# A change to a kernel

A Trainium2 kernel in raw Bass. Each change is traced through the code before it is run; then its result is given, and at the end why.

## The inputs

From the reference program:

~~~python
D_MODEL = 1024
BATCH = 1
SEQ = 512
DEPTH = 1
POOL_WINDOWS = (2, 4, 8, 16)
POOL_GROUPS = len(POOL_WINDOWS)
POOL_GROUP_DIM = D_MODEL // 16
POOL_WIDTH = POOL_GROUPS * POOL_GROUP_DIM
ATTN_PATTERNS = ((128, 1), (512, 4), (2048, 16))
N_ATTN_GROUPS = len(ATTN_PATTERNS)
HEAD_DIM = 64
HEADS_PER_GROUP = 4
N_ATTN_HEADS = N_ATTN_GROUPS * HEADS_PER_GROUP
ATTN_WIDTH = N_ATTN_HEADS * HEAD_DIM
ATTN_OUT_WIDTH = HEADS_PER_GROUP * HEAD_DIM
ROPE_THETA = 10000.0
BLOCK = 128
N_BRANCHES = 2
IN_WIDTH = POOL_WIDTH + 3 * ATTN_WIDTH + N_BRANCHES * D_MODEL
D_FF = ((8 * D_MODEL // 3 + 255) // 256) * 256
N_MOD = 9
EPS = 1e-6
DEPTH_2 = 2
N_MIXERS = 2
N_CONV_LAYERS = (DEPTH_2 + N_MIXERS - 1) // N_MIXERS
N_ATTN_LAYERS = DEPTH_2 // N_MIXERS
CONV_WIDTH = 3
N_HEADS = 16
KV_LATENT = 128
N_IDX_HEADS = 8
IDX_DIM = 64
TOPK_MAX = 256
Q_BLOCK = 128
ATTN_IN_WIDTH = N_HEADS * KV_LATENT + KV_LATENT + N_IDX_HEADS * IDX_DIM + IDX_DIM + N_IDX_HEADS
N_BUCKETS = 32
def setup_inputs(seed=0):
    out = dict(first_inputs(seed))
    for name, value in second_inputs(seed + 1).items():
        if name != "x":
            out[name + "_2"] = value
    return out
def setup_inputs(seed=0):
    import zlib
    import numpy as np
    out = dict(_drawn_inputs(seed))
    spreads = {}
    factors = {'g_norm_ffn1': 4.297,
     'g_norm_mix': 4.205,
     'pool_scale': 2.729,
     'g_norm_ffn2': 4.483,
     'kv_norm_g_2': 8.0,
     'kidx_ln_g_2': 8.0,
     'kidx_ln_b_2': 8.0,
     'router_bg_2': 6.78,
     'router_be_2': 8.0}
    for name, (base, spread) in spreads.items():
        noise = np.random.default_rng([zlib.crc32(name.encode()), seed]).standard_normal(out[name].shape)
        drawn = base * np.exp(spread * noise) if base else spread * noise
        out[name] = __import__('jax').numpy.asarray(drawn.astype(out[name].dtype))
    for name, factor in factors.items():
        out[name] = (out[name] * factor).astype(out[name].dtype)
    return out
~~~

## The kernel

This version passes the check below. Parts that the changes do not touch are left out, as marked.

~~~python
from contextlib import ExitStack
import numpy as np
import concourse.bass as bass
from concourse import mybir
F32 = mybir.dt.float32
I32 = mybir.dt.int32
U32 = mybir.dt.uint32
F32R = mybir.dt.float32r
ALU = mybir.AluOpType
ACT = mybir.ActivationFunctionType
AXX = mybir.AxisListType.X
P = 128
SEQ = 512
# ... lines 14 to 18 left out
HEAD = 64
# ... lines 20 to 22 left out
CLASSES = 4
# ... lines 24 to 29 left out
IDX_DIM = 64
LATENT = 128
HEADS2 = 16
TOPK = SEQ // 4
BUCKETS = 32
# ... lines 35 to 46 left out
ADA_FIRST = 8
# ... lines 48 to 54 left out
for _name, _n in (("b_ada", 72), ("g_ffn1", 8), ("g_mix", 8), ("g_ffn2", 8), ("g_final", 8), ("c", 8),
                  ("pool_scale", 2), ("conv_k", 24), ("ln1_g", 16), ("ln1_b", 16), ("ln2_g", 16), ("ln2_b", 16)):
    PC[_name] = _at
    _at += _n
N_PARAM = _at
# ... lines 60 to 70 stand in the diff
    q = np.arange(P)[None, :]
    def put(name, a):
        c[:a.shape[0], CC[name]:CC[name] + a.shape[1]] = a
    put("ident", (p == q).astype(np.float32))
    put("causal", np.where(q <= p, 0.0, NEG))
# ... lines 76 to 88 stand in the diff
    for k in range(CLASSES):
        d = k + CLASSES * p - s
        c[:, CC["band"] + k * SEQ:CC["band"] + (k + 1) * SEQ] = np.where((d >= 0) & (d <= 128), 0.0, NEG)
    t = np.arange(SEQ)
    for tile in range(2):
        for half in range(2):
            w = 2 ** (1 + 2 * tile + half)
            at = CC["recip"] + tile * SEQ
            c[64 * half:64 * half + 64, at:at + SEQ] = (np.float32(1) / np.minimum(t + 1, w).astype(np.float32))[None]
    inv = np.float32(10000.0) ** (-np.arange(0, HEAD, 2, dtype=np.float32) / np.float32(HEAD))
    c[:, CC["invf"]] = np.tile(inv, P // 32)
    dist = np.maximum(SEQ - 1 - np.arange(640), 0)
    large = 16 + (np.log(np.maximum(dist, 1).astype(np.float32) / np.float32(16)) / np.float32(np.log(8.0))
                  * np.float32(16)).astype(np.int32)
    bucket = np.where(dist < 16, dist, np.minimum(large, BUCKETS - 1))
    put("bucket", (np.arange(BUCKETS)[:, None] == bucket[None, :]).astype(np.float32))
# ... lines 105 to 107 left out
        self.eng, self.sem, self.n = eng, sem, 0
# ... lines 109 to 113 left out
def build(nc, A, out):
    with ExitStack() as ctx:
# ... lines 116 to 118 left out
        def sem(name):
            if name not in _sems:
                _sems[name] = ctx.enter_context(nc.semaphore(name))
            return _sems[name]
# ... lines 123 to 130 left out
        keep = sb("keep", [P, N_KEEP])
# ... lines 132 to 153 left out
        with nc.sbuf_tensor("arena", [P, 28544], F32) as arena, nc.sbuf_tensor("ring", [P, RING, CHUNK], F32) as ring:
# ... lines 155 to 157 left out
        bank = [ctx.enter_context(nc.psum_tensor(f"bank{i}", [P, 512], F32)) for i in range(8)]
        ident = keep[:, CC["ident"]:CC["ident"] + P]
        causal = keep[:, CC["causal"]:CC["causal"] + P]
        before = keep[:, CC["before"]:CC["before"] + P]
        counting = keep[:, CC["count"]:CC["count"] + 2 * MAX_TURNS]
# ... lines 163 to 168 stand in the diff
            v = arena[:, at:at + n]
            if len(shape) == 2:
                v = v.rearrange("p (a b) -> p a b", a=shape[0])
            if len(shape) == 3:
                v = v.rearrange("p (a b c) -> p a b c", a=shape[0], b=shape[1])
            return v
        def rounded(at, a, b):
            assert at + a * b <= 28544
            return parts[:, at:at + a * b].rearrange("p (a b) -> p a b", a=a)
# ... lines 178 to 183 left out
        G = area(0, FT, SEQ)
# ... lines 185 to 197 left out
        Q = area(0, 6, SEQ)
        K = area(3072, 6, SEQ)
# ... lines 200 to 206 left out
        PRC = area(12384, 2, SEQ)
        PD = area(13408, 2, SEQ)
        GT = area(14432, 16, SEQ)
        cosT = area(22624, SEQ)
# ... lines 211 to 217 stand in the diff
        RT = area(26208, 2, SEQ)
        RT2 = area(9216, SEQ)
        AC_MIX = area(27232, 2, 2, 256)
        TB = area(26624, 3, SEQ)
# ... lines 222 to 292 left out
        def tail_banks(t):
            at = (6, 0, 2, 4)[t]
            return bank[at], bank[at + 1]
# ... lines 296 to 318 left out
        def ada_chunks(n):
            for _ in range(n):
                a = first["ada"]
                if a < ADA_FIRST:
                    stream_a.append((flat(A["w_ada"], 2 * (a % 4), 2, D * (1 - a // 4), D), 2, D, "ada_mm", a + 1))
                else:
                    stream_a.append((tall(A["w_ada"], 256 * a, 256), KT, 256, "ada_step", steps_before(a) + 8))
# ... lines 326 to 329 left out
        def ffn_stream(i):
            first[f"ffn{i}"] = len(stream_a)
            w = A[f"w_ffn{i + 1}_in"]
# ... lines 333 to 337 left out
            outs(stream_a, f"ffn{i}_out", A[f"w_ffn{i + 1}_out"], FT)
# ... lines 339 to 341 left out
        for c, n in [(7, 4)] + [(c, 6 + 2 * c) for c in range(7)] + [(8, MIX), (9, MIX)]\
                + [(10 + g, MIX + 2 + 2 * g) for g in range(8)]:
            mix_at[c] = len(stream_a)
            stream_a.append((tall(A["w_in"], 256 * c, 256), KT, 256, "mix_tile", n))
# ... lines 346 to 349 left out
        stream_a.append((flat(A["w_pool_branch"], 0, 2, 0, 1024), 2, 1024, "merge_ab", 8))
        stream_a.append((flat(A["w_attn_branch"], 0, 2, 0, 1024), 2, 1024, "merge_ab", 8))
        outs(stream_a, "mix_out", A["w_out"], KT)
        ffn_stream(1)
        first["conv"] = len(stream_a)
        for j in range(4):
            for which, at in enumerate((1024, 2048, 0)):
                stream_a.append((tall(A["conv_w_in"], at + 256 * j, 256), KT, 256,
                                 ("conv_c", "conv_h", "conv_b")[which], 2 * j + 2))
        outs(stream_a, "conv_out", A["conv_w_out"], KT)
        first["dsa"] = 0
        latent_index = [(tall(A["attn_w_in"], HEADS2 * LATENT, LATENT), 0, LATENT),
                        (tall(A["attn_w_in"], HEADS2 * LATENT + LATENT + IDX_HEADS * IDX_DIM, 72), LATENT, LATENT + 72)]
        stream_b.append((latent_index, KT, LATENT + 72, "kv_mm", TT))
        for n in range(2):
            stream_b.append((tall(A["attn_w_in"], (HEADS2 + 1) * LATENT + 256 * n, 256), KT, 256, "qi_mm", 2 * n + 2))
        for c in range(8):
            stream_b.append((tall(A["attn_w_in"], 256 * c, 256), KT, 256, "dsa_q", 2 * c + 2))
        outs(stream_b, "dsa_out", A["attn_w_out"], HEADS2)
# ... lines 369 to 464 left out
        ATT = dict(mm=16, s=16, max=16, e=16, ri=16, p=16, tp=8, pt=8, pv=16, y=8)
# ... lines 466 to 473 left out
        def _(sp):
            def load(which, n):
                src, nk, cols, _, _ = streams[which][n]
                slot = slots[which][n]
                if isinstance(src, list):
                    for piece, c0, c1 in src:
                        sp.dma_start(wview(slot, nk, cols)[:, :, c0:c1], piece).then_inc(sem(f"w_{slot}"), 16)
                    return
                sp.dma_start(wview(slot, nk, cols), src).then_inc(sem(f"w_{slot}"), 16)
            def rows_of(layer, j, e):
                w = ("exp_w1", "exp_w3", "exp_w2")[j]
                one = A[w][layer, e:e + 1] if isinstance(e, int) else A[w][layer, bass.ds(e, 1)]
                return one.rearrange("a (p k) n -> p (a k) n", p=P)
            def matrix(layer, j, i, e):
                dst = W13[i][:, j].rearrange("p (k n) -> p k n", k=KT) if j < 2 else W2[i]
                sp.dma_start(dst, rows_of(layer, j, e)).then_inc(sem(f"w_e{3 * i + j}"), 16)
# ... lines 490 to 492 left out
            for n in range(len(stream_a)):
                if n == 2:
                    sp.dma_start(xtok, A["x"].rearrange("a (t p) d -> p (a t) d", p=P)).then_inc(sem("x_in"), 16)
# ... lines 496 to 546 left out
        def _(pool):
# ... lines 548 to 552 left out
            pool.dma_start(posi, A["positions"][0].partition_broadcast(P)).then_inc(sem("rows"), 16)
            pool.wait_ge(sem("ffn_a"), 2)
            for l in range(2):
                pool.dma_start(rw[:, l, :, 0:GROUPS], A["router_wg"][l].rearrange("(k p) n -> p k n", p=P))\
                    .then_inc(sem("rows"), 16)
                pool.dma_start(rw[:, l, :, GROUPS:72], A["router_we"][l].rearrange("(k p) n -> p k n", p=P))\
                    .then_inc(sem("rows"), 16)
                pool.dma_start(rbias[:, l, 0:GROUPS], A["router_bg"][l].partition_broadcast(P)).then_inc(sem("rows"), 16)
                pool.dma_start(rbias[:, l, GROUPS:72], A["router_be"][l].partition_broadcast(P)).then_inc(sem("rows"), 16)
            pool.dma_start(kvg[:], A["kv_norm_g"][0].partition_broadcast(P)).then_inc(sem("rows"), 16)
            pool.dma_start(lng[:], A["kidx_ln_g"][0].partition_broadcast(P)).then_inc(sem("rows"), 16)
            pool.dma_start(lnb[:], A["kidx_ln_b"][0].partition_broadcast(P)).then_inc(sem("rows"), 16)
            pool.wait_ge(sem("side_out"), 1)
            pool.dma_start(lnrows.rearrange("v (k p) -> (v k) p", p=P), LROW[0:64]).then_inc(sem("ln_vectors"), 16)
            pool.wait_ge(sem("ln_vectors"), 16)
# ... lines 568 to 575 stand in the diff
                           .rearrange("p (a b) -> p a b", a=2)).then_inc(mixc, 16)
            st.did(pool.memset(wpool, 0.0))
            st.wait()
            for g in range(4):
                r = 64 * (g % 2)
                pool.dma_start(wpool[r:r + 64, g // 2, r:r + 64], A["w_pool"][g]).then_inc(sem("wpool"), 16)
            st.did(pool.memset(PB[:, :, 0:16], 0.0))
# ... lines 583 to 589 stand in the diff
            st.wait()
            st.did(pool.tensor_tensor(PS4[:, :, N], PS2[:, :, N], PS2[:, :, 14:526], ALU.add))
            st.wait()
            st.did(pool.tensor_tensor(PD[0:64, 0], PS2[0:64, 0, N], PRC[0:64, 0], ALU.mult))
            st.wait()
# ... lines 595 to 605 left out
            for layer in range(2):
# ... lines 607 to 617 left out
                        pool.dma_start(ROWS[:, v], lnrows[row].partition_broadcast(P)).then_inc(sem("ln_vectors"), 16)
                else:
                    pool.wait_ge(sem("mv"), 8)
                    pool.dma_start(ROW2, lnrows[4].partition_broadcast(P)).then_inc(sem("ln_vectors"), 16)
                    pool.dma_start(BKT[0:BUCKETS], A["consts"][0:BUCKETS, CC["bucket"]:CC["bucket"] + 640])\
                        .then_inc(sem("bias_dma"), 16)
                    pool.dma_start(RB[0:BUCKETS], A["rel_bias"]).then_inc(sem("bias_dma"), 16)
# ... lines 625 to 631 left out
                    pool.wait_ge(sem("ln_vectors"), 48)
# ... lines 633 to 637 left out
                    pool.dma_start(ROW2, lnrows[6].partition_broadcast(P)).then_inc(sem("ln_vectors"), 16)
                    pool.wait_ge(sem("ln_vectors"), 64)
# ... lines 640 to 642 left out
        def _(act):
            st = Steps(act, sem("act_step"))
            A_ = nc.scalar.activation
            act.dma_start(par[:], A["params"]).then_inc(sem("par"), 16)
            act.dma_start(keep[:], A["consts"][:, 0:N_KEEP]).then_inc(sem("keep"), 16)
            def evac(dst, src, s):
                A_(dst, src, ACT.Copy).then_inc(sem(s), 1)
# ... lines 650 to 658 left out
            def weights_high(i, j=None, more=0):
# ... lines 660 to 665 left out
                A_(buf, ring[:, slots[which][n], 0:nk * cols], ACT.Copy).then_inc(sem("w_high"), 1)
            def tile_high(dst, src):
                A_(dst, src, ACT.Copy).then_inc(sem("t_high"), 1)
            def out_high(name, kts, rhs, dst, ready, norm_no=None):
                n = 2 * -(-kts // 4)
                for q in range(n):
# ... lines 672 to 675 left out
                    if kts > KT or q < n // 2:
# ... lines 677 to 679 left out
                        for k in range(k0, min(k0 + 4, kts)):
                            if q < n // 2:
                                ready(k)
                            tile_high(dst[0][:, out_slot(name, q) + k - k0], rhs(k))
# ... lines 684 to 691 left out
            def norm(i, shift, split=False):
# ... lines 693 to 699 left out
                A_(small[:, 48:52], bank[0][:, 0:4] if i else small[:, 60:64], ACT.Sqrt, scale=1.0 / D,
# ... lines 701 to 724 left out
            def ffn(i):
                a, silu, base, s0 = sem("ffn_a"), sem("ffn_silu"), FT * i, split_at[f"ffn{i}"]
                def tile(j, r):
                    act.wait_ge(a, j + (base + 1))
                    dst = G[:, j] if isinstance(j, int) else G[:, bass.ds(j, 1)].rearrange("p a s -> p (a s)")
                    A_(dst, bank[2 * (r % 2)][:], ACT.Silu).then_inc(silu, 1)
# ... lines 731 to 752 left out
            def lifted(j, t):
                act.wait_ge(sem("lt"), 8 * j + 2 * t + 1)
                for k in range(4):
                    A_(U[:, k, P * t:P * t + P], turned_banks(j, t)[0][:, P * k:P * k + P], ACT.Identity,
                       scale=ln_col(j, "g", k), bias=ln_col(j, "b", k)).then_inc(sem("u_low"), 1)
# ... lines 758 to 760 left out
            def normal(t):
                act.wait_ge(sem("nmr"), t + 1)
                A_(HT[:, t, 0:512], tail_banks(t)[0][:], ACT.Identity, scale=RS[:, t:t + 1], bias=NMR[:, t:t + 1])\
                    .then_inc(sem("xn_act"), 1)
            def rounded_rows(t):
                act.wait_ge(sem("u_high"), 16 + 4 * t + 4)
                act.wait_ge(sem("u_low"), 16 + 4 * t + 4)
                A_(UQ[0][:, :, P * t:P * t + P], U[:, :, P * t:P * t + P], ACT.Copy).then_inc(sem("t_high"), 1)
# ... lines 769 to 794 left out
            def moe(l):
                A_(ONES, ones[:], ACT.Copy, scale=float(EXPERTS)).then_inc(sem("moe_ge"), 1)
                A_(NUMBER, counting[:, 0:EXPERTS], ACT.Copy, scale=1.0 / (P * EXPERTS)).then_inc(sem("moe_ge"), 1)
                A_(BEFORE, before, ACT.Copy, scale=float(EXPERTS)).then_inc(sem("moe_ge"), 1)
# ... lines 799 to 802 left out
                def residual_back(t):
                    act.wait_ge(sem("xt_low"), 5 * l + t + 1 + (t == 3))
                    act.wait_ge(sem("resid_tp"), 4 * l + t + 1)
                    for h in range(2):
                        x = A_(HT[:, t, 512 * h:512 * h + 512], bank[RESID_BANKS[t][h]][:], ACT.Copy)
# ... lines 808 to 814 left out
                act.wait_ge(sem("ln_vectors"), 32)
# ... lines 816 to 819 left out
                def rows_low(i):
                    act.wait_ge(sem("turn_xtp"), i * 2 + 1)
                    for k in range(4):
                        x = A_(XW[:, k], bank[2][:, P * k:P * k + P], ACT.Identity, scale=gpart[:, l, k:k + 1],
                               bias=gpart[:, 2 + l, k:k + 1])
                    x.then_inc(sem("turn_xw"), 1)
                def spread_back(i):
                    act.wait_ge(sem("turn_oht"), i + 1)
                    A_(WL, bank[3][:, 0:1], ACT.Copy).then_inc(sem("turn_wl"), 1)
# ... lines 829 to 836 left out
                def weighted(i):
                    act.wait_ge(sem("turn_wl"), i + 1)
                    for h in range(2):
                        act.wait_ge(sem("turn_y"), i * 2 + (h + 1))
                        A_(YH[:, h], bank[4 + h][:], ACT.Copy, scale=WL).then_inc(sem("turn_yh"), 1)
# ... lines 842 to 858 left out
                    one_turn(i, True)
                one_turn(n, False)
            norm(0, lambda k: mod[:, k:k + 1], True)
            act.wait_ge(sem("side_tp"), 1)
            evac(LROW[0:64], bank[7][0:64, 64:64 + P], "side_out")
# ... lines 864 to 876 stand in the diff
                    evac(PB[:, m - 4, 16:528], src, "mix_evac")
                elif m < 12:
                    act.wait_ge(sem("tables"), 2)
                    evac(Q[:, m - 6], src, "mix_evac")
                elif m < 18:
                    evac(K[:, m - 12], src, "mix_evac")
                else:
                    evac(V[:, 1:3, m - 18], src.rearrange("p (g n) -> p g n", g=2), "mix_evac")
# ... lines 885 to 887 left out
            for k in range(2):
                act.wait_ge(sem("yp_mm"), k + 1)
                A_(YP[:, k], bank[6 + k][:], ACT.Copy, scale=col("pool_scale", k)).then_inc(sem("yp"), 1)
            def branch_gate(g):
                act.wait_ge(sem("mix_tile"), MIX + g + 1)
                A_(GT[:, g], bank[7][:], ACT.Sigmoid).then_inc(sem("mix_evac"), 1)
# ... lines 894 to 899 left out
            def scaled(p):
                for s in range(2):
                    u = 2 * p + s
                    act.wait_ge(sem("att_ri"), u + 1)
                    A_(S1[:, u % 4], S1[:, u % 4], ACT.Copy, scale=small[:, 32 + u:33 + u]).then_inc(sem("att_p"), 1)
            def turned(p):
                act.wait_ge(sem("att_tp"), p + 1)
                act.wait_ge(sem("att_pv"), 2 * p)
                for s in range(2):
                    st.did(A_(PT1[:, s, 0:512], bank[4 + s][:], ACT.Copy))
                A_(PT1[:, :, 512:768], bank[6][:].rearrange("p (s n) -> p s n", s=2), ACT.Copy).then_inc(sem("att_pt"), 1)
# ... lines 911 to 964 left out
            def query(h):
                act.wait_ge(sem("dsa_q"), h + 1)
                A_(Q2[:, h], query_bank(h)[:], ACT.Copy, scale=-LATENT ** -0.5).then_inc(sem("q2"), 1)
# ... lines 968 to 974 left out
            for qb in range(1, TT):
                for h in range(IDX_HEADS):
# ... lines 977 to 979 left out
                    A_(IR[:, m % 2, 0:(qb + 1) * P], bank[m % 4][:, 0:(qb + 1) * P], ACT.Relu,
                       scale=IDX_DIM ** -0.5).then_inc(sem("idx_relu"), 1)
# ... lines 982 to 987 left out
            for i in range(len(units) + 3):
                if i < len(units):
                    n = (units[i][0] + 1) * P
                    act.wait_ge(sem("att_max"), ATT["max"] + i + 1)
                    A_(S2[:, i % 4, 0:n], S2[:, i % 4, 0:n], ACT.Exp, scale=-1.0, bias=DS[:, i:i + 1],
                       accum_out=DS[:, 64 + i:65 + i]).then_inc(sem("att_e"), 1)
                if 0 <= i - 1 < len(units):
# ... lines 995 to 997 left out
                    A_(S2[:, u % 4, 0:n], S2[:, u % 4, 0:n], ACT.Copy, scale=DS[:, 128 + u:129 + u])\
                        .then_inc(sem("att_p"), 1)
                if i >= 3:
                    u = i - 3
                    n = (units[u][0] + 1) * P
                    if u % 2 == 0:
# ... lines 1004 to 1006 left out
                        A_(probs(u), bank[2][:, 0:n].rearrange("p (j q) -> p j q", q=P), ACT.Copy)\
# ... lines 1008 to 1017 left out
        def _(dve):
# ... lines 1019 to 1025 left out
            def ada(n, a, r, more=0, buf=AC):
                landed(dve, "a", n, more)
                if not isinstance(a, int) or a > ADA_FIRST:
                    dve.wait_ge(sem("ada_step"), steps_before(a))
# ... lines 1030 to 1037 left out
                            dve.wait_ge(sem("ada_step"), steps_before(a) + k)
                        i = STT(out=acc, in0=w[:, k], scalar=csil[:, k:k + 1], in1=acc, op0=ALU.mult, op1=ALU.add)
                    i.then_inc(sem("ada_step"), 1)
                dve.wait_ge(sem("ada_step"), steps_before(a) + KT)
                TTn(pair_[:, 0], pair_[:, 0], pair_[:, 1], ALU.add).then_inc(sem("ada_step"), 1)
                dve.wait_ge(sem("ada_step"), steps_before(a) + KT + 1)
                nc.vector.transpose(pair_[:, 1], pair_[:, 0]).then_inc(sem("ada_step"), 1)
                dve.wait_ge(sem("ada_step"), steps_before(a) + KT + 2)
                at = a * 8 - 8 * ADA_FIRST
                dst = ada_part[:, at:at + 8] if isinstance(a, int) else ada_part[:, bass.ds(at, 8)]
                nc.vector.tensor_reduce(dst, pair_[:, 1].rearrange("p (c q) -> p c q", q=32), AXX, ALU.add)\
                    .then_inc(sem("ada_step"), 1)
# ... lines 1050 to 1067 left out
            def tile_low(m, pair, at, src):
                dve.wait_ge(sem("t_high"), m + 1)
                TTn(pair[1][:, at], src, pair[0][:, at].bitcast(F32), ALU.subtract).then_inc(sem("t_low"), 1)
# ... lines 1071 to 1116 left out
            def ffn(i):
                b, g, silu, base, s0 = sem("ffn_b"), sem("ffn_g"), sem("ffn_silu"), FT * i, split_at[f"ffn{i}"]
                def tile(j, r):
                    dve.wait_ge(silu, j + (base + 1))
                    dve.wait_ge(b, j + (base + 1))
                    dst = G[:, j] if isinstance(j, int) else G[:, bass.ds(j, 1)].rearrange("p a s -> p (a s)")
                    TTn(dst, bank[2 * (r % 2) + 1][:], dst, ALU.mult).then_inc(g, 1)
# ... lines 1124 to 1165 left out
            def deep_add(j, t, half, src):
                n = 4 * j + (4 + t if half else t) + 1
                h = HT[:, t, 512 * half:512 * half + 512]
                STT(out=h, in0=h, scalar=ALPHA, in1=src, op0=ALU.mult, op1=ALU.add).then_inc(sem("ht"), 1)
# ... lines 1170 to 1193 left out
                    dve.wait_ge(sem("ln_vectors"), 96)
# ... lines 1195 to 1230 left out
            def angles():
                dve.wait_ge(sem("rows"), 16 * 12)
                ang, k1, turn = TB[:, 0], TB[:, 1], TB[:, 2]
# ... lines 1234 to 1236 left out
                seq(TSc(k1, ang, 1.0 / (2 * np.pi), big, ALU.mult, ALU.add))
                seq(TSc(k1, k1, big, None, ALU.subtract))
                c1 = 6.28125
                c2 = float(np.float32(np.round((2 * np.pi - c1) * 2 ** 22) / 2 ** 22))
                c3 = float(2 * np.pi - c1 - c2)
# ... lines 1242 to 1244 left out
                seq(TSc(k1, ang, float(np.pi / 2), None, ALU.add))
                seq(TSc(turn, k1, float(np.pi), float(-2 * np.pi), ALU.is_gt, ALU.mult))
                seq(TTn(k1, k1, turn, ALU.add))
# ... lines 1248 to 1261 left out
            dve.wait_ge(sem("keep"), 16)
# ... lines 1263 to 1284 left out
                if k < KT - 1:
                    dve.wait_ge(sem("v_mm"), k + 1)
                else:
                    dve.wait_ge(sem("mix_tile"), 4)
                tile_low(tiles_at["mix"] + k, UM, k, U[:, k])
# ... lines 1290 to 1295 stand in the diff
                    if r == 6:
                        weights_low(split_at["mix"] + 7)
                if r % 2 == 0 and r // 2 < ADA_ALL - ADA_FFN:
# ... lines 1299 to 1305 stand in the diff
                TTn(t, RT[:, 0], RT[:, 1], ALU.add).then_inc(sem("rope"), 1)
                dve.wait_ge(sem("rope"), r + 1)
            ada_mod(ADA_FFN, ADA_ALL)
            dve.wait_ge(sem("ada_mod"), ADA_ALL)
            modulated_gates(2)
# ... lines 1311 to 1313 left out
            def masked(p):
                c = p % CLASSES
# ... lines 1316 to 1318 left out
                for s in range(2):
# ... lines 1320 to 1322 left out
                    st.did(STT(out=S[:, 0:512], in0=lo[:], scalar=HEAD ** -0.5, in1=band[:, c],
                               op0=ALU.mult, op1=ALU.add))
                    st.did(STT(out=S[:, 512:640], in0=hi[:, 0:P], scalar=HEAD ** -0.5, in1=causal,
                               op0=ALU.mult, op1=ALU.add))
                    STT(out=S[:, 640:768], in0=hi[:, P:2 * P], scalar=HEAD ** -0.5, in1=mod4,
# ... lines 1328 to 1339 left out
            def mixed(p):
                hp, c = p // CLASSES, p % CLASSES
                dve.wait_ge(sem("att_pv"), 2 * p + 2)
                nc.vector.tensor_copy(YA[:, hp, c:SEQ:CLASSES], bank[4][:, 0:P]).then_inc(sem("att_y"), 1)
# ... lines 1344 to 1346 left out
                inverse(p)
                if p:
                    mixed(p - 1)
                if 1 <= p < 7:
                    weights_low(split_at["gates"] + p + 1)
# ... lines 1352 to 1358 stand in the diff
                dve.wait_ge(sem("merge_ab"), d + 1)
                st.did(TTn(MG[:, d], bank[4 + (2 * d) % 4][:], GT[:, d], ALU.mult))
                st.did(TTn(RT2[:], bank[4 + (2 * d + 1) % 4][:], GT[:, 8 + d], ALU.mult))
                st.wait()
# ... lines 1363 to 1403 left out
            dve.wait_ge(sem("side_out"), 9)
            deep_out("conv_out", 2, 0, 0)
            layer_norm(0, lambda t: deep_out("conv_out", 2, 0, 1, (t,)))
            def moe(l):
# ... lines 1408 to 1417 left out
                el, oh, tie, oh1, oh2, rest8 = [r[:, at:at + 32].rearrange("p (t e) -> p t e", t=TT)
                                                for at in (336, 368, 400, 432, 464, 496)]
                E0, E1, tmp = [r[:, at:at + 256].rearrange("p (t n) -> p t n", t=TT) for at in (528, 1792, 1536)]
# ... lines 1421 to 1516 left out
                dve.wait_ge(sem("ln_vectors"), 32)
# ... lines 1518 to 1594 left out
            for t in range(TT):
                at = 200 * (t % 2)
                st.did(nc.vector.tensor_copy(CKV[:, t], bank[6 + t // 2][:, at:at + LATENT]))
# ... lines 1598 to 1602 left out
            for t in range(TT):
                at = 200 * (t % 2) + LATENT
                st.did(nc.vector.tensor_copy(KI[:, t, 0:64], bank[6 + t // 2][:, at:at + 64]))
                st.did(TSc(W8[:, t], bank[6 + t // 2][:, at + 64:at + 72], IDX_HEADS ** -0.5, None, ALU.mult))
# ... lines 1607 to 1670 left out
            for i in range(len(units) + 8):
                if i < len(units):
# ... lines 1673 to 1675 left out
                    dve.wait_ge(sem("att_mm"), ATT["mm"] + i + 1)
# ... lines 1677 to 1707 left out
        def _(pe):
            mm, tp = nc.tensor.matmul, nc.tensor.transpose
            pe.wait_ge(sem("pool_step"), 1)
            def ada_fold(a0, a1):
                pe.wait_ge(sem("ada_step"), steps_before(a1))
                for c in range(4):
                    x = mm(bank[7][32 * c:32 * c + 32, 0:2 * (a1 - a0)], fold,
                           BLOCKS[:, 2 * (a0 - ADA_FIRST):2 * (a1 - ADA_FIRST), c], start=True, stop=True)
                x.then_inc(sem("ada_mm"), a1 - a0)
            def ada_rows(a):
# ... lines 1718 to 1721 left out
                for half in range(2):
                    for k in range(2):
                        at = 32 * ((2 * half + 2 * a + k) % 4)
                        x = mm(bank[4 + half][at:at + 32, :], CZ[:, 2 * (a % 4) + k], w[:, k, 512 * half:512 * half + 512],
                               start=(a % 4 < 2), stop=(a % 4 > 1))
                x.then_inc(sem("ada_mm"), 1)
            def ada_sums(v):
                for half in range(2):
                    pe.wait_ge(sem("ada_row"), 2 * v + half + 1)
                    for q in range(4):
                        c = 16 * v + 4 * half + q
                        x = mm(bank[7][:, c:c + 1], AROW[:, half, P * q:P * q + P], ones[:, 0:1], start=True, stop=True)
                x.then_inc(sem("ada_sum"), 1)
            def sums(i, k, first_, ready, n):
                pe.wait_ge(sem(ready), n)
                for t in range(TT):
                    x = mm(bank[0][:, t:t + 1], U[:, k, P * t:P * t + P], ones[:, 0:1],
# ... lines 1739 to 1741 left out
            def rstd(i):
                for t in range(TT):
                    pe.wait_ge(sem("diag"), TT * i + t + 1)
                    x = mm(bank[6][:, P * t:P * t + P], ones[:], diag[:, t], start=True, stop=True)
# ... lines 1746 to 1755 left out
            pe.wait_ge(sem("keep"), 16)
# ... lines 1757 to 1770 left out
            def passes(o, w, cols, x, first_, last_):
                for n, (a, b) in enumerate(((w[0], x[0]), (w[0], x[1]), (w[1], x[0]))):
                    i = mm(o, a[:, cols[0], cols[1]], b,
# ... lines 1774 to 1808 left out
            def outproj(name, kts, x, norm_no=None):
                i, t = split_at[name], tiles_at[name]
                n = -(-kts // 4)
                def product(half, c, k, d):
                    q = half * n + c
                    at = 4 * (q % 2) + k - 4 * c
                    return passes(bank[4 * half + d][:], both(i + q), (k - 4 * c, slice(P * d, P * d + P)),
                                  (x[0][:, at], x[1][:, at]), k == 0, k == kts - 1)
# ... lines 1817 to 1843 left out
            def token_output(name, kts, x, turn, logits):
                i, tl, n = split_at[name], tiles_at[name], kts // 4
                def product(half, c, k, t):
                    q = half * n + c
                    at = out_slot(name, q) + k - 4 * c
                    w = both(i + q)
                    for m, (a, b) in enumerate(((x[0], w[0]), (x[0], w[1]), (x[1], w[0]))):
                        last = mm(bank[4 * half + t][:], a[:, at, P * t:P * t + P], b[:, k - 4 * c, :],
# ... lines 1852 to 1862 left out
                for t in range(TT):
                    for c in (n - 2, n - 1):
# ... lines 1865 to 1868 left out
                        if t == TT - 1:
                            last.then_inc(sem(name + "_used"), 1)
                            if c == n - 2:
                                turn(2)
                    if t < TT - 1:
                        last.then_inc(sem("out_bank"), 1)
                        if t:
                            turn(t - 1)
# ... lines 1877 to 1880 left out
                turn(3)
# ... lines 1882 to 1891 left out
            def logits_of(l, t):
                for k in range(4):
                    for half, ready in enumerate(("u_low", "u_high")):
                        pe.wait_ge(sem(ready), 32 * l + 4 * t + (k if t else 3) + 1)
                        x = mm(bank[0][:, 72 * t:72 * t + 72], U[:, 4 * half + k, P * t:P * t + P], rw[:, l, 4 * half + k],
                               start=(k == half == 0), stop=(k == 3 and half == 1))
# ... lines 1898 to 1911 stand in the diff
                pe.wait_ge(sem("u"), k + 1)
                for t in range(TT):
                    x = mm(bank[t][:, 0:256], U[:, k, P * t:P * t + P], w[:, k, :], start=(k == 0), stop=(k == KT - 1))
                    if k == KT - 1:
                        x.then_inc(sem("mix_tile"), 1)
                if k < KT - 1:
                    x.then_inc(sem("v_mm"), 1)
            for m in range(4, MIX):
                pe.wait_ge(sem("mix_evac"), m - 3)
# ... lines 1921 to 1928 left out
                else:
                    t = m - 18
                    pe.wait_ge(sem("w_low"), split_at["mix"] + 9)
                    lo = slots["a"][mix_at[8]]
                    for k in range(KT):
                        w = [v[:, at:at + 2, 256 * k:256 * k + 256] for v, at in ((WHM, 1), (ring_low, lo))]
                        for n, (a, b) in enumerate(((UM[0], w[0]), (UM[0], w[1]), (UM[1], w[0]))):
# ... lines 1936 to 1943 stand in the diff
            pe.wait_ge(sem("wpool"), 64)
            pe.wait_ge(sem("ada_mod"), ADA_ALL)
            for k in range(2):
                mm(bank[6 + k][:], wpool[:, k], PD[:, k], start=True, stop=True).then_inc(sem("yp_mm"), 1)
            def scores(p):
                hp, c = p // CLASSES, p % CLASSES
                pe.wait_ge(sem("att_s"), 2 * p)
                for g in range(3):
                    for s in range(2):
                        R = slice(64 * s, 64 * s + 64)
                        keys = K[R, hp, :] if g == 0 else K[R, 2 * g + hp, c:SEQ:CLASSES]
                        dst = bank[2 * s][:] if g == 0 else bank[2 * s + 1][:, P * (g - 1):P * g]
                        x = mm(dst, Q[R, 2 * g + hp, c:SEQ:CLASSES], keys, start=True, stop=True)
                        if g == 2:
                            x.then_inc(sem("att_mm"), 1)
            def branch_gate(g):
                i = split_at["gates"] + g // 2
                pe.wait_ge(sem("w_low"), i + 1)
                pe.wait_ge(sem("mix_evac"), MIX + g)
# ... lines 1963 to 1966 left out
            def turned(p):
                pe.wait_ge(sem("att_p"), 2 * p + 2)
                pe.wait_ge(sem("att_y"), p)
                for s in range(2):
                    for j in range(6):
                        dst = bank[4 + s][:, P * j:P * j + P] if j < 4 else bank[6][:, P * (2 * s + j - 4):P * (2 * s + j - 3)]
                        x = tp(dst, S1[:, 2 * (p % 2) + s, P * j:P * j + P], ident)
                x.then_inc(sem("att_tp"), 1)
            def values(p):
                hp, c = p // CLASSES, p % CLASSES
                pe.wait_ge(sem("att_pt"), p + 1)
                for j in range(6):
                    v = V[:, 0, j] if j < 4 else V[:, j - 3, c]
                    for s in range(2):
                        h = 2 * hp + s
                        x = mm(bank[4][64 * s:64 * s + 64, 0:P], v[:, 64 * h:64 * h + 64], PT1[:, s, P * j:P * j + P],
# ... lines 1983 to 1985 left out
            pe.wait_ge(sem("mix_evac"), MIX)
            pe.wait_ge(sem("rope"), 12)
# ... lines 1988 to 2003 left out
            for d in range(KT):
                if d == 1:
                    pe.wait_ge(sem("mix_evac"), MIX + 16)
                if d >= 2:
                    pe.wait_ge(sem("merged"), d - 1)
                for b, y in enumerate((YP, YA)):
                    for k in range(2):
                        x = mm(bank[4 + (2 * d + b) % 4][:], chunk("a", n + b)[:, k, P * d:P * d + P], y[:, k],
# ... lines 2012 to 2020 left out
                    pe.wait_ge(sem("side_out"), g)
# ... lines 2022 to 2049 left out
            pe.wait_ge(sem("side_out"), 9)
            pe.wait_ge(sem("rows"), 16 * 12)
            token_output("conv_out", KT, UP, lambda t: turn_tokens(0, t), lambda t: logits_of(0, t))
            def moe(l):
# ... lines 2054 to 2062 left out
                mm(counts, ONES, NUMBER.unsqueeze(1).broadcast_to([P, 5, EXPERTS]), start=True, stop=False)
                pe.wait_ge(sem("moe_ea"), l + 1)
                mm(counts[:, 0:4], BEFORE, EA, start=False, stop=False)
                for j in range(TT):
                    x = mm(counts[:, 1:5], ONES, EAZ[:, 3 - j:7 - j], start=False, stop=(j == 3))
# ... lines 2068 to 2071 left out
                def gather(i, first_=False):
# ... lines 2073 to 2076 left out
                    for h in range(2):
                        for t in range(TT):
# ... lines 2079 to 2083 left out
                            mm(bank[2 + h][:], OH[:, t], XTH[:, t, 512 * h:512 * h + 512], start=(t == 0), stop=False)
                            x = mm(bank[2 + h][:].rearrange("p (k a) -> p k a", k=4), OH[:, t],
# ... lines 2086 to 2093 left out
                def back(i):
# ... lines 2095 to 2097 left out
                    for t in range(TT):
                        x = mm(bank[3][:, 0:1], WS[:, t], ones[:, 0:1], start=(t == 0), stop=(t == TT - 1))
                    x.then_inc(sem("turn_oht"), 1)
                def up(i, p, landed16):
# ... lines 2102 to 2104 left out
                    for k in range(KT):
                        for e in range(2):
                            for f in range(2):
                                c0 = D_EXP * k + f
                                lanes_at = LANES * (2 * e + f)
                                x = mm(bank[p][lanes_at:lanes_at + LANES, 0:2 * P].rearrange("p (w n) -> p w n", w=2),
# ... lines 2111 to 2114 left out
                def turn(i):
# ... lines 2116 to 2118 left out
                def down(i, landed16):
# ... lines 2120 to 2124 left out
                    for h in range(2):
                        for f in range(2):
                            for e in range(QUAD):
                                x = mm(bank[4 + h][LANES * e:LANES * e + LANES, :],
# ... lines 2129 to 2131 left out
                def scatter(i, t, h, at):
                    for j, part in enumerate((YH, YL)):
                        x = mm(bank[at][:], OHT[:, P * t:P * t + P], part[:, h], start=(j == 0), stop=(j == 1))
# ... lines 2135 to 2141 left out
                def one_turn(i, landed16):
                    hidden_rows(i, landed16)
                    gather(i + 1)
                    turn(i)
# ... lines 2146 to 2167 left out
                def residual_in(t):
                    for h in range(2):
                        mm(tail_banks(t)[h][:], ident, HT[:, t, 512 * h:512 * h + 512], start=True, stop=False)
                def last_scatter(t, h):
                    for j, part in enumerate((YH, YL)):
                        x = mm(tail_banks(t)[h][:], OHT[:, P * t:P * t + P], part[:, h], start=False, stop=(j == 1))
# ... lines 2174 to 2184 left out
                turn(n)
# ... lines 2186 to 2195 left out
                if l == 0:
# ... lines 2197 to 2201 left out
                    mm(bank[2][0:HEADS2, :], RB[0:BUCKETS], BKT[0:BUCKETS, 0:512], start=True, stop=True)
                    mm(bank[3][0:HEADS2, 0:P], RB[0:BUCKETS], BKT[0:BUCKETS, 512:640], start=True, stop=True)\
                        .then_inc(sem("vb_mm"), 1)
                    latent(3)
            def latent(t):
# ... lines 2207 to 2210 left out
                at = 200 * (t % 2)
                for k in range(KT):
                    x = mm(bank[6 + t // 2][:, at:at + 200], U[:, k, P * t:P * t + P], chunk("b", 0)[:, k],
# ... lines 2214 to 2218 left out
            for c in range(2):
# ... lines 2220 to 2223 left out
                for n in range(2):
                    pe.wait_ge(*((sem("w_high"), i + 1), (sem("w_low"), i + 1))[n])
                    for j in range(2):
                        for k in range(KT):
                            mm(bank[2 * c + j][:], w[n][:, k, P * j:P * j + P], UQ[0][:, k], start=(k == n == 0), stop=False)
            for t in range(TT):
                pe.wait_ge(sem("t_low"), tiles_at["dsa_q"] + t + 1)
            for b in range(4):
                w = both(split_at["dsa_qi"] + b // 2)[0]
                for k in range(KT):
                    x = mm(bank[b][:], w[:, k, P * (b % 2):P * (b % 2) + P], UQ[1][:, k], start=False, stop=(k == KT - 1))
# ... lines 2235 to 2239 left out
            for j in range(2):
                for k in range(KT):
                    for n in range(2):
                        mm(query_bank(j)[:], w[n][:, k, P * j:P * j + P], UQ[0][:, k], start=(k == n == 0), stop=False)
            for j in range(2):
                for k in range(KT):
                    x = mm(query_bank(j)[:], w[0][:, k, P * j:P * j + P], UQ[1][:, k], start=False, stop=(k == KT - 1))
# ... lines 2247 to 2259 left out
            for qb in range(1, TT):
                for h in range(IDX_HEADS):
# ... lines 2262 to 2267 left out
                    mm(bank[m % 4][:, 0:n], QI[R, h // 2, P * qb:P * qb + P], KIT[R, 0:n], start=True, stop=True)\
# ... lines 2269 to 2280 left out
            def logits(u):
# ... lines 2282 to 2285 left out
                mm(bank[u % 2][:, 0:n], Q2[:, h, qb * P:qb * P + P], CKVT[:, 0:n], start=True, stop=False)
                mm(bank[u % 2][:, 0:n], IDENT[:, 0], MASK[:, qb - 1, 0:n] if qb else CAUSAL[:, 0], start=False, stop=True)\
# ... lines 2288 to 2327 left out
def kernel(**inputs):
# ... lines 2329 to 2333 left out
    arrays, A = {}, {}
    def give(name, a):
        a = _np.ascontiguousarray(a)
        arrays[f"in_{name}"] = a
        A[name] = nc.dram_tensor(f"in_{name}", a.shape, _mybir.dt.from_np(a.dtype), kind="ExternalInput").ap()
# ... lines 2339 to 2351 left out
~~~

## The check

Each version is built for the chip and then run in the instruction-level simulator with its race detector on. The run must end, and the outputs must be finite and agree with the reference within bounds. A version can fail by a data race, a semaphore race, a deadlock, NaN or inf, wrong values, a read of memory that it has not written, or a refusal by the build. The simulator fills memory that was never written with NaN and refuses most reads of bytes that still belong to an earlier tile. The race detector takes semaphore waits and drains, with what follows from them, as order. Queue order serves between TensorE's matmuls and transposes, except in the row-tile case below; on another engine it does not order a compute instruction's write after an earlier compute instruction's read, whatever the distance. It also counts as data races, when nothing orders them, two engines on one PSUM bank and 32-partition quadrant, reads included; two matmuls from different row tiles of one tiling mode into one bank and quadrant; and two Pool instructions in which different Q7 cores both read or both write the same 16 partitions, the cores being counted from each operand's start partition. A wait on an engine's compute instruction covers its earlier compute instructions. Most reads of SBUF or PSUM bytes last written under another tensor's name are refused, padding included.

## Change 1, to the kernel above

~~~diff
--- before.py
+++ after.py
@@ -60,11 +60,11 @@
 CC = {}
 _at = 0
 for _name, _n in (("ident", P), ("causal", P), ("before", P), ("count", 2 * MAX_TURNS), ("lane", P), ("invf", 1),
-                  ("fold", 32), ("rot", P), ("mod4", P), ("band", CLASSES * SEQ), ("recip", 2 * SEQ), ("bucket", 640)):
+                  ("fold", 32), ("turn", 1), ("mod4", P), ("band", CLASSES * SEQ), ("recip", 2 * SEQ), ("bucket", 640)):
     CC[_name] = _at
     _at += _n
 N_CONST = _at
-N_KEEP = CC["rot"]
+N_KEEP = CC["mod4"]
 def constants():
     c = np.zeros((P, N_CONST), np.float32)
     p = np.arange(P)[:, None]
@@ -76,13 +76,7 @@
     put("before", (p < q).astype(np.float32))
     put("count", np.broadcast_to(np.arange(2 * MAX_TURNS), (P, 2 * MAX_TURNS)))
     put("lane", np.broadcast_to(EXPERTS * (q % LANES) + q // LANES, (P, P)))
-    rot = np.zeros((P, P))
-    for m in range(P):
-        if m % HEAD < HEAD // 2:
-            rot[m + HEAD // 2, m] = -1.0
-        else:
-            rot[m - HEAD // 2, m] = 1.0
-    put("rot", rot)
+    put("turn", np.where(p % HEAD < HEAD // 2, -1.0, 1.0))
     put("fold", (p % 32 == q[:, :32]).astype(np.float32))
     put("mod4", np.where((q <= p) & ((p - q) % 4 == 0), 0.0, NEG))
     s = np.arange(SEQ)[None, :]
@@ -163,6 +157,7 @@
         lane = keep[:, CC["lane"]:CC["lane"] + P]
         invf = keep[:, CC["invf"]:CC["invf"] + 1]
         fold = keep[:, CC["fold"]:CC["fold"] + 32]
+        turn_sign = keep[:, CC["turn"]:CC["turn"] + 1]
         def area(at, *shape):
             n = int(np.prod(shape))
             assert at + n <= 28544, (at, shape)
@@ -211,7 +206,6 @@
         sinT = area(23136, SEQ)
         band = area(23648, CLASSES, SEQ)
         mod4 = area(25696, P)
-        rotm = area(25824, P)
         wpool = area(25952, 2, P)
         YA = area(26208, 2, SEQ)
         YP = area(27232, 2, SEQ)
@@ -568,8 +562,7 @@
             pool.dma_start(gpart[:], lnrows[0:4].rearrange("v (p k) -> p v k", p=P)).then_inc(sem("ln_vectors"), 16)
             pool.wait_ge(sem("ffn0_out_used"), 12)
             mixc = sem("mix_const")
-            for name, dst in (("rot", rotm), ("mod4", mod4)):
-                pool.dma_start(dst, A["consts"][:, CC[name]:CC[name] + P]).then_inc(mixc, 16)
+            pool.dma_start(mod4, A["consts"][:, CC["mod4"]:CC["mod4"] + P]).then_inc(mixc, 16)
             pool.dma_start(band, A["consts"][:, CC["band"]:CC["band"] + CLASSES * SEQ]
                            .rearrange("p (a b) -> p a b", a=CLASSES)).then_inc(mixc, 16)
             pool.dma_start(PRC, A["consts"][:, CC["recip"]:CC["recip"] + 2 * SEQ]
@@ -583,7 +576,7 @@
             st.did(pool.memset(PS2[:, :, 0:16], 0.0))
             st.did(pool.memset(PS4[:, :, 0:16], 0.0))
             pool.wait_ge(sem("mix_evac"), 6)
-            pool.wait_ge(mixc, 64)
+            pool.wait_ge(mixc, 48)
             st.wait()
             N = slice(16, 528)
             st.did(pool.tensor_tensor(PS2[:, :, N], PB[:, :, N], PB[:, :, 15:527], ALU.add))
@@ -864,13 +857,20 @@
             ffn(0)
             norm(1, lambda k: mod[:, 24 + k:25 + k])
             act.wait_ge(sem("angles"), 1)
-            A_(sinT, TB[:, 0], ACT.Sin).then_inc(sem("tables"), 1)
+            A_(sinT, TB[:, 0], ACT.Sin, scale=turn_sign).then_inc(sem("tables"), 1)
             A_(cosT, TB[:, 1], ACT.Sin).then_inc(sem("tables"), 1)
             weights_high(split_at["mix"] + 1)
             weights_high(split_at["mix"] + 2)
+            def halves_swapped(r, src):
+                if r >= 2:
+                    act.wait_ge(sem("rope"), r - 1)
+                for at in range(0, P, 32):
+                    A_(bank[4 + r % 2][at:at + 32, :], src[at ^ 32:(at ^ 32) + 32, :], ACT.Copy)
             for m in range(MIX):
                 act.wait_ge(sem("mix_tile"), m + 1)
                 src = bank[m % 4][:]
+                if 6 <= m < 18:
+                    halves_swapped(m - 6, bank[m % 4])
                 if m < 4:
                     evac(V[:, 0, m], src[:, 0:256], "mix_evac")
                 elif m < 6:
@@ -1290,6 +1290,7 @@
             weights_low(split_at["mix"] + 1)
             dve.wait_ge(sem("tables"), 2)
             weights_low(split_at["mix"] + 2)
+            dve.wait_ge(sem("mix_const"), 48)
             for r in range(12):
                 if r % 2 == 0:
                     weights_low(split_at["mix"] + (3, 4, 5, 6, 8, 9)[r // 2])
@@ -1299,7 +1300,7 @@
                     a = ADA_FFN + r // 2
                     ada(ada_mix[a], a, a, buf=AC_MIX)
                 t = Q[:, r] if r < 6 else K[:, r - 6]
-                dve.wait_ge(sem("rot"), r + 1)
+                dve.wait_ge(sem("mix_evac"), r + 7)
                 st.did(TTn(RT[:, 0], t, cosT, ALU.mult))
                 st.did(TTn(RT[:, 1], bank[4 + r % 2][:], sinT, ALU.mult))
                 st.wait()
@@ -1352,7 +1353,7 @@
             mixed(7)
             dve.wait_ge(sem("att_y"), 8)
             dve.wait_ge(sem("mix_evac"), MIX + 16)
-            dve.wait_ge(sem("mix_const"), 64)
+            dve.wait_ge(sem("mix_const"), 48)
             for d in range(KT):
                 if d:
                     dve.wait_ge(sem("merged"), d)
@@ -1898,14 +1899,6 @@
                 x.then_inc(sem("moe_logits"), 1)
             ffn(0)
             norm(1)
-            def rot(r):
-                if r == 0:
-                    pe.wait_ge(sem("mix_const"), 64)
-                pe.wait_ge(sem("mix_evac"), r + 7)
-                if r >= 2:
-                    pe.wait_ge(sem("rope"), r - 1)
-                src = Q[:, r] if r < 6 else K[:, r - 6]
-                mm(bank[4 + r % 2][:], rotm, src, start=True, stop=True).then_inc(sem("rot"), 1)
             landed(pe, "a", mix_at[7])
             w = chunk("a", mix_at[7])
             for k in range(KT):
@@ -1936,8 +1929,6 @@
                             x = mm(bank[m % 4][:].rearrange("p (g n) -> p g n", g=2), a[:, k, t:SEQ:CLASSES], b,
                                    start=(k == n == 0), stop=(k == KT - 1 and n == 2))
                 x.then_inc(sem("mix_tile"), 1)
-                if 0 <= m - 8 < 12:
-                    rot(m - 8)
                 if m == 20:
                     ada_fold(ADA_FFN, ADA_ALL)
             pe.wait_ge(sem("pool_d"), 1)
~~~

### Trace

1. Hunks in order.
 - `CC`: `rot` (128 columns) becomes `turn` (1 column); `N_KEEP` moves to `CC["mod4"]`.
 - `constants()`: the rot matrix becomes a ±1 column.
 - New view `turn_sign` of `keep`; `rotm` (arena 25824..25952) goes.
 - Pool: one `mix_const` DMA fewer; its wait goes 64 → 48.
 - ACT: Sin takes `scale=turn_sign`; new `halves_swapped` reads bank m%4 and writes banks 4/5 in four 32-partition copies, waiting on `rope`.
 - DVE: new wait `mix_const` 48; the wait on `rot` becomes `mix_evac` r+7; a later wait goes 64 → 48.
 - PE: `rot` and its calls are removed, with its waits on `mix_const`, `mix_evac` and `rope`.

2. Same mathematics? The old matmul gives out[m] = sum over p of rot[p,m]·src[p]: −src[m+32] for m%64 < 32, otherwise src[m−32]. The new copies use `at ^ 32`: 0←32, 32←0, 64←96, 96←64. Multiplied by sinT, the lower half of each head needs −1, and `np.where(p % HEAD < HEAD // 2, -1.0, 1.0)` gives that. The sign sits inside Sin: sin(−x) = −sin(x), and negation preserves the magnitude of the reduced angle. No printed line uses sinT outside the rope product. Values agree.

3. Is `turn` loaded? `p` is [P,1], so `put` fills one column. `keep` is [P, N_KEEP] and is loaded from columns 0..N_KEEP; `turn` follows `fold` and precedes `mod4`, hence inside. `keep` grows by 4 bytes per partition. Does ACT see it in time? ACT passes `act.wait_ge(sem("angles"), 1)`. DVE waits `keep` 16 near its start, and its angle work uses the resident `invf`, so the increment of `angles` follows that wait. The DMA's full 16 is therefore ordered before Sin. A [P,1] scale is the pointer form of ACTIVATE.

4. `mix_const`: the remaining DMAs are mod4, band and recip, 3 × 16 = 48. All three printed waits ask for 48, the full total, so no partial count is accepted. The old DVE path to band and mod4 ran through PE's wait and `rot`; `dve.wait_ge(sem("mix_const"), 48)` before the r loop replaces it. Pool issues these after `ffn0_out_used` 12, which does not depend on the rope loop.

5. Operand legality of the copies: the Trainium skill's PSUM page allows ScalarE fp32 reads and writes in PSUM. Each copy covers 32 partitions from 0/32/64/96 and 512 fp32, one bank. ACT writes partitions in another quadrant than it reads; each operand has its own start, and each lies within one quadrant. DVE then multiplies one PSUM input by SBUF sinT, as before.

6. First trip, m=6, r=0. ACT waits `mix_tile` 7, reads bank 2 and writes bank 4. Could bank 4 still have an earlier reader? The ffn0 output products used banks 4–7; DVE folds them into the residual that norm(1) sums, and PE tiles wait `u`. `mix_tile` 7 therefore follows those reads. r=1 writes bank 5 by the same chain. `rstd` uses bank 6 and `ada_fold` bank 7. No conflict on banks 4/5.

7. Middle trip, m=11, r=5. ACT waits `rope` ≥ 4, meaning DVE trips 0..3 finished. Trip 3 read bank 5, and its final add came after `st.wait()`, so overwriting bank 5 is ordered. Trip 4, perhaps still running, reads bank 4. The copy input is bank 3; PE rewrites bank 3 at m=15 after `mix_evac` 12, incremented by the evac of m=11, which follows the copies on ACT. A wait on an engine's compute instruction covers its earlier compute instructions. Last trip, m=17, r=11: waits `rope` 10, trip 9 done, writes bank 5.

8. DVE side: `mix_evac` r+7. Evac m raises the count to m+1 and m=r+6, so r+7 is exactly this tile's evac into Q or K; the four copies precede it. The reads of `t` and of bank 4 + r%2 are both covered. DVE's in-place write of Q[:, r] formerly had to follow PE's read; that read no longer exists.

9. Removed waits on PE. Tiles m still wait `mix_evac` m−3 and their weights. `pe.wait_ge(sem("rope"), 12)` before attention remains, covering banks 4/5 and Q/K. Does DVE's first RT write (26208..27232) lose an order? RT overlaps TB; DVE waits `tables` 2 for ACT's Sin reads. Older PE accesses stay behind `mix_evac` 7, which follows `mix_tile` 7. The order holds.

10. Can ACT's new wait deadlock? At m=8 ACT needs DVE trip 0, which needs `weights_low(mix+3)`. So the high part of mix+3 must be issued before ACT reaches m=8. Likewise trip 2 (mix+4) against m=10, trip 4 (mix+5) against m=12. The tight ones: m=14 waits `rope` 7, so trip 6 with mix+6 and mix+7; and m=16 waits `rope` 9, so trip 8 with mix+8. Is ACT's high part of mix+7 issued before m=14 and of mix+8 before m=16? Those calls sit in lines 885 to 887, left out.

11. What the printed lines bound: two high parts are issued before the loop, and mix+3 by m=9. Continuing one per two tiles puts mix+7 by m=17 at the loosest. Reusing the buffer of a chunk three back, as `WHM`'s rows 1 and 2 for the last pair suggest, frees it for mix+3 after m=5, mix+7 after m=13 and mix+8 after m=15. The second placement meets the new waits; the first would be too late for m=14. Nothing printed shows a later one, so no cycle is established.

12. Ring loads: a slot is released by `mix_tile` or `ada_step`. DVE's ada work at even r precedes that trip's rope; PE runs up to four tiles ahead of ACT's evac, and now waits for less. The exact ring depth is left out; no printed release depends on a later ACT trip.

13. Weighing: arithmetic, counts and bank ordering close. The riskiest new access is ACT's write of banks 4/5 beside DVE's reads, closed by `act.wait_ge(sem("rope"), r - 1)` and `dve.wait_ge(sem("mix_evac"), r + 7)`. The remaining doubt is a deadlock through the unseen placement of high parts. The forecast is a pass.

Verdict before the run: it passes the check (chance of passing: 83 in 100).

### Result

The version passed the check.

## Why change 1 passed

A near version failed with a data race:

~~~text
RaceCondition: Single-core race (core 0)
WRITE(arena) without proper synchronization with prior op READ(arena) that updates ln_vectors to 16, but this WRITE only waited on ln_vectors >= 0. The prior op is SDMA packets on SWDGE queue 0 (qPoolDynamic) engines 0,1,2,3,4,5,6,7,8,9,10,11,12,13,14,15 (#12 on engine 0).
Prior Instruction I-714 :  PL DMACopy wait:S[side_out]>=1 out=[dt.float32@ln_rows_set:[[128, 64], [1, 128]]] in=[dt.float32@arena_set+28160:[[28544, 64], [1, 128]]] queue=qPoolDynamic mode=Copy oob_is_err=True cce_op=AluOpType.bypass single_packet=False ant_dge_precooked=False  update:S[ln_vectors]+=16
[cut]
~~~

From that version to this one:

~~~diff
--- before.py
+++ after.py
@@ -1291,4 +1291,5 @@
             dve.wait_ge(sem("tables"), 2)
             weights_low(split_at["mix"] + 2)
+            dve.wait_ge(sem("mix_const"), 48)
             for r in range(12):
                 if r % 2 == 0:
~~~

The easiest break is a wait that the removed `rot` path supplied by transit. `LROW[0:64]`, at arena column 28160 and 128 columns wide, is read by the Pool DMA that fills `lnrows`. `AC_MIX = area(27232, 2, 2, 256)` ends at 28256, so `ada(ada_mix[a], a, a, buf=AC_MIX)` on DVE can write columns 28160 to 28255. Pool waits `ln_vectors` 16 for that DMA before it issues the `mix_const` DMAs. In the old kernel PE waited `mix_const` 64 before the first `rot` matmul, and DVE waited `rot`, so DVE inherited the order from trip 1 on. The new `mix_evac` wait comes from ACT and carries nothing from Pool's `ln_vectors` wait.

`dve.wait_ge(sem("mix_const"), 48)` before the loop restores it: three DMAs, 3 × 16. The near version differs only by lacking that line. Its message names the Pool DMA's read at `arena_set+28160` and a write that waited on `ln_vectors >= 0`. The writer is cut; the `AC_MIX` write is likely, since `TB` ends at 28160, `RT` at 27232, and `YP` is written only after PE's `pool_d` wait. The rule, that DVE's write here needs a path of waits or drains from the earlier DMA read's completion, comes from the check and the message.

On a chip. No chip run of this version is shown, and a pass in the simulator leaves that open.

The trace in hindsight. The forecast was right. The deciding line was found in step 4 but credited with the wrong job: "The old DVE path to band and mod4 ran through PE's wait" leaves out the Pool DMA's read of `LROW`. Band and mod4 have another path, since PE waits `pool_d` before `scores` and Pool has by then waited `mixc` 48. Step 9 asked about DVE's first `RT` write (26208 to 27232) and never about `AC_MIX` (27232 to 28256), written in the same loop. The recount of `rope`, `mix_evac` and 3 × 16 agrees. Steps 10 to 12 rested on left-out lines and a guess about `WHM`; the pass settles their deadlock doubt.

To carry over. When a change removes a cross-engine wait, list every write that follows it on the waiting engine, scratch buffers that alias older arena regions included, and check that a remaining wait still reaches each earlier DMA read of those bytes.
